# A change to a kernel

A Trainium2 kernel in raw Bass. Each change is traced through the code before it is run; then its result is given, and at the end why.

## The inputs

From the reference program:

~~~python
D_MODEL = 1024
BATCH = 1
SEQ = 512
DEPTH = 2
N_POOL_LAYERS = DEPTH // 2
N_ATTN_LAYERS = DEPTH - N_POOL_LAYERS
POOL_WINDOWS = (2, 4, 8, 16)
N_POOL_GROUPS = len(POOL_WINDOWS)
POOL_GROUP_DIM = D_MODEL // N_POOL_GROUPS
BRANCHES = ((128, 1), (512, 4), (2048, 16))
N_BRANCHES = len(BRANCHES)
HEAD_DIM = 64
N_HEADS = D_MODEL // HEAD_DIM
D_ATTN = N_HEADS * HEAD_DIM
ATTN_BLOCK = 128
D_FF = 2816
CONV_WIDTH = 3
EPS = 1e-6
ADA_SCALE = 0.5
CHUNK = 64
HEAD_DIM_2 = 128
MIX_WIDTH = D_MODEL
RET_WIDTH = MIX_WIDTH // 2
SB_WIDTH = MIX_WIDTH - RET_WIDTH
N_RET_HEADS = RET_WIDTH // HEAD_DIM_2
N_SB_HEADS = SB_WIDTH // HEAD_DIM_2
D_FF_2 = ((8 * D_MODEL // 3 + 255) // 256) * 256
SB_BLOCK = 128
ROPE_BASE = 10000.0
IN_WIDTHS = (RET_WIDTH, RET_WIDTH, RET_WIDTH, RET_WIDTH, SB_WIDTH, SB_WIDTH, SB_WIDTH)
IN_WIDTH = sum(IN_WIDTHS)
IN_SPLITS = tuple(int(c) for c in np.cumsum(IN_WIDTHS)[:-1])
_drawn_inputs = setup_inputs
def setup_inputs(seed=0):
    out = dict(first_inputs(seed))
    for name, value in second_inputs(seed + 1).items():
        if name != "x":
            out[name + "_2"] = value
    return out
def setup_inputs(seed=0):
    import zlib
    import numpy as np
    out = dict(_drawn_inputs(seed))
    spreads = {}
    factors = {'kv_norm_g': 4.282,
     'kv_ada_b': 5.988,
     'ffn_conv_b': 6.619,
     'ret_norm_g_2': 5.876,
     'sb_norm_g_2': 3.352,
     'norm2_g_2': 3.292,
     'final_g_2': 2.865}
    for name, (base, spread) in spreads.items():
        noise = np.random.default_rng([zlib.crc32(name.encode()), seed]).standard_normal(out[name].shape)
        drawn = base * np.exp(spread * noise) if base else spread * noise
        out[name] = __import__('jax').numpy.asarray(drawn.astype(out[name].dtype))
    for name, factor in factors.items():
        out[name] = (out[name] * factor).astype(out[name].dtype)
    return out
~~~

## The kernel

This version passes the check below. Parts that the changes do not touch are left out, as marked.

~~~python
import math
from contextlib import ExitStack
import numpy as np
import concourse.bass as bass
from concourse import mybir
F32 = mybir.dt.float32
F32R = mybir.dt.float32r
ALU = mybir.AluOpType
ACT = mybir.ActivationFunctionType
AX_X = mybir.AxisListType.X
D, S, F, KC, FC, HC = 1024, 512, 2816, 8, 22, 11
NEG = -1.0e30
EPS = 1e-6
SLOT = 2048
WSLOT = HC * 128
GRP = 5
PAIR_TILES = [("w_kv", 0, "k"), ("attn_w_q", 0, "q"), ("w_kv", 1, "k"), ("attn_w_q", 1, "q"), ("w_kv", 2, "k"),
              ("attn_w_q", 2, "q"), ("w_kv", 0, "v"), ("w_kv", 1, "v"), ("w_kv", 2, "v")]
HEADS = [(kind, x) for x in range(4) for kind in "sr"]
HEAD_TILES = {"r": (("k", 4), ("q", 0), ("v", 8), ("g", 12)), "s": (("k", 20), ("q", 16), ("v", 24))}
def plan():
    def ada(name, layer, first, blocks):
        return [("ada", first + i, [(name, layer, 0, KC, b, 1) for b in blocks[i:i + 2]])
                for i in range(0, len(blocks), 2)]
    def pairs(tiles):
        return [("main", None, tiles[i:i + 2]) for i in range(0, len(tiles), 2)]
    def mix(main, side, n=1):
        out, side = [], list(side)
        for m in main:
            out.append(m)
            out += side[:n]
            side = side[n:]
        return out, side
    def square(name, layer, blocks):
        return [(name, layer, 0, KC, n, 1) for n in blocks]
    def ffn(gate, up, down, layer):
        out = []
        for half in range(2):
            for j in range(half * HC, half * HC + HC):
                out.append(("main", None, [(gate[0], layer, 0, KC, gate[1] + j, 1),
                                           (up[0], layer, 0, KC, up[1] + j, 1)]))
            out += [("main", None, [(down, layer, half * HC, HC, n, 1)]) for n in range(8)]
        return out
# ... lines 44 to 59 left out
        for name, g, what in PAIR_TILES:
# ... lines 61 to 71 left out
    return units
def words(tile):
    return tile[3] * tile[5] * 128
COLS = [("ada_b", 96), ("kv_ada_b", 16), ("norm1_g", 16), ("norm2_g", 16), ("pool_scale", 8),
        ("kv_norm_g", 8), ("final_g", 8), ("norm1_g_2", 16), ("norm2_g_2", 16), ("final_g_2", 8),
        ("ret_norm_g_2", 8), ("sb_norm_g_2", 8), ("ffn_conv_w", 132), ("ffn_conv_b", 44)]
COL = {}
NCOL = 0
# ... lines 80 to 82 left out
def slopes():
    def pow2(m):
        start = 2.0 ** (-(2.0 ** -(math.log2(m) - 3)))
        return [start ** (i + 1) for i in range(m)]
    s = np.asarray(pow2(32) + pow2(64)[0::2][:16], dtype=np.float32)
    return (-np.sort(-s)).reshape(3, 16)
# ... lines 89 to 117 left out
    def __init__(self, ns, sem):
        self.ns, self.sem, self.n, self.met = ns, sem, 0, {}
    def wait(self, *tokens):
        for t in tokens:
            if t is None:
                continue
            if isinstance(t, list):
                self.wait(*t)
                continue
            sem, value = t
            if self.met.get(id(sem), 0) < value:
                self.ns.wait_ge(sem, value)
                self.met[id(sem)] = value
    def sig(self, ins):
        ins.then_inc(self.sem, 1)
        self.n += 1
        return (self.sem, self.n)
    def last(self):
        return (self.sem, self.n)
class Slot:
    def __init__(self, sem):
        self.sem, self.n = sem, 0
    def sig(self, ins):
        ins.then_inc(self.sem, 16)
        self.n += 16
        return (self.sem, self.n)
def program(nc, stream, cd, colsd, xt, basd, attd, retd, out):
# ... lines 145 to 148 left out
    SL = slopes()
    top = ExitStack()
    with top:
        def sbuf(name, n, dt=F32, ctx=top):
            return ctx.enter_context(nc.sbuf_tensor(name, [128, n], dt))
        def sem(name):
            return top.enter_context(nc.semaphore(name))
        XT = sbuf("XT", 4096)
        H1H, H1L = sbuf("H1H", 4096, F32R), sbuf("H1L", 4096, F32R)
        RAW = [sbuf(f"RAW{i}", SLOT) for i in range(2)]
        WH = [sbuf(f"WH{i}", WSLOT, F32R) for i in range(3)]
        WL = [sbuf(f"WL{i}", WSLOT, F32R) for i in range(3)]
        SS, SG = sbuf("SS", 512), sbuf("SG", 512)
        CO = sbuf("CO", NCOL)
        MOD = sbuf("MOD", 112)
        AB = sbuf("AB", 40)
        KON = sbuf("KON", 2)
        BAS = sbuf("BAS", 704)
        PS = [top.enter_context(nc.psum_tensor(f"PS{i}", [128, 512], F32)) for i in range(8)]
        free = [None] * 8
        PE, DVE = Engine(nc.tensor, sem("pe")), Engine(nc.vector, sem("dve"))
        SC, PO = Engine(nc.scalar, sem("act")), Engine(nc.gpsimd, sem("pool"))
        SP = Engine(nc.sync, None)
# ... lines 172 to 175 left out
        IDENT, ONES, UNEG, NONES = (BAS[:, 128 * i:128 * i + 128] for i in range(4))
        STRICT = BAS[:, 512:640]
        ONE, EPSC = KON[:, 0:1], KON[:, 1:2]
        top.enter_context(nc.Block())
        def chunk(buf, k):
            return buf[:, 512 * k:512 * k + 512]
        def xk(k):
            return chunk(XT, k)
        def cols(name, i, n):
            return CO[:, COL[name] + i:COL[name] + i + n]
        def col(name, i):
            return cols(name, i, 1)
        def act(out_, in_, fn=ACT.Copy, w=(), **kw):
            SC.wait(*w)
            return SC.sig(nc.scalar.activation(out_, in_, fn, **kw))
        def tt(out_, a, b, op, w=(), e=None):
            e = e or DVE
            e.wait(*w)
            return e.sig(e.ns.tensor_tensor(out_, a, b, op))
        def stt(out_, a, s, b, op0, op1, w=()):
            DVE.wait(*w)
            return DVE.sig(nc.vector.scalar_tensor_tensor(out_, a, s, b, op0, op1))
        def ts(out_, a, s1, s2, op0, op1=None, w=()):
            DVE.wait(*w)
            if op1 is None:
                return DVE.sig(nc.vector.tensor_scalar(out_, a, s1, None, op0))
            return DVE.sig(nc.vector.tensor_scalar(out_, a, s1, s2, op0, op1))
        def mms(items, w=()):
            PE.wait(*w)
            for it in items:
                if len(it) > 5:
                    PE.wait(it[5])
                ins = nc.tensor.matmul(it[0], it[1], it[2], start=it[3], stop=it[4], skip_group_check=True)
            return PE.sig(ins)
        def turn4(bk, srcs, w):
            PE.wait(*w, free[bk], bastok)
            for n, src in enumerate(srcs):
                ins = nc.tensor.transpose(PS[bk][:, 128 * n:128 * n + 128], src, IDENT)
            return PE.sig(ins)
        def table(name):
            nc.scalar.preload_act_table_set(name + "_and_others")
# ... lines 217 to 226 left out
        def load():
            while nload[0] < len(units):
                u = nload[0]
                kind = units[u][0]
                n = order[kind]
                ring = 2 if kind == "main" else 3
                if n >= ring and not ready_at.get((kind, n - ring)):
                    return
                i = n % ring
# ... lines 236 to 244 left out
        def finished(kind):
            ready_at[(kind, seen[kind])] = True
            seen[kind] += 1
            load()
        def ada_unit(u):
            i = place[u]
            first = units[u][1]
            for q in range(2):
                src = AR[i][:, 1024 * q:1024 * q + 1024]
                bias = col("ada_b", first + q) if first < 96 else col("kv_ada_b", first - 96 + q)
                DVE.wait(loaded[u], condtok[0], cotok)
                t = DVE.sig(nc.vector.tensor_tensor_reduce(src, src, COND[:, :], 1.0, bias, ALU.mult, ALU.add,
                                                           MOD[:, first + q:first + q + 1]))
            arafree[i] = modtok[0] = t
            finished("ada")
        def prepare(t):
            while ntile[0] <= t and ntile[0] < len(tiles):
                u, j = tiles[ntile[0]]
                while nunit[0] < u:
                    if units[nunit[0]][0] == "ada":
                        ada_unit(nunit[0])
                    nunit[0] += 1
                spec = units[u][2][j]
                base = sum(words(x) for x in units[u][2][:j])
                n, i, s = words(spec), place[u], ntile[0] % 3
                src = RAW[i][:, base:base + n]
                hi = act(WH[s][:, 0:n], src, w=(loaded[u], wfree[s]))
                e = PO if usepool[0] else DVE
                lo = tt(WL[s][:, 0:n], src, WH[s][:, 0:n].bitcast(F32), ALU.subtract, w=(hi, loaded[u], wfree[s]),
                        e=e)
                wtok[ntile[0]] = lo
                if j == len(units[u][2]) - 1:
                    rawfree[i] = lo
                    nunit[0] = u + 1
                    finished("main")
                ntile[0] += 1
        cur = [0]
        def take(name):
            t = cur[0]
            cur[0] += 1
            u, j = tiles[t]
            assert units[u][2][j][0] == name, (name, units[u][2][j])
            prepare(t)
            prepare(t + ahead[0])
            return t % 3, wtok[t], units[u][2][j]
        ring = [0]
        ALLB = (0, 1, 2, 3, 4, 5, 6)
        def bank(banks=ALLB):
            ring[0] += 1
            return banks[ring[0] % len(banks)]
        def three(bank_ap, s, o, hi, lo, first, last, rt=None):
            wh, wl = WH[s][:, o:o + 128], WL[s][:, o:o + 128]
            return [(bank_ap, wh, hi, first, False, rt), (bank_ap, wh, lo, False, False),
                    (bank_ap, wl, hi, False, last)]
        early_tiles = []
        def tile(name, hl, ready=None, banks=ALLB):
            if early_tiles:
                t, bk, m = early_tiles.pop(0)
                prepare(t + ahead[0])
                return bk, m
            s, tok, spec = take(name)
            bk = bank(banks)
            hi, lo = hl
            items = []
            for k in range(spec[3]):
                items += three(PS[bk][:, :], s, 128 * k, chunk(hi, k), chunk(lo, k), k == 0, k == spec[3] - 1,
                               ready[k] if ready else None)
            m = mms(items, w=(tok, free[bk]))
            wfree[s] = m
            return bk, m
        def group(names, hls, readys, korder=tuple(range(8)), split=4, hooks=(), banks=ALLB):
            t0 = cur[0]
            hooks = dict(hooks)
            prepare(t0 + len(names) - 1)
            got = []
            for n in names:
                t = cur[0]
                cur[0] += 1
                u, j = tiles[t]
                assert units[u][2][j][0] == n
                got.append((t, bank(banks)))
            toks = []
            def part(x, ks):
                t, bk = got[x]
                items = []
                for k in ks:
                    items += three(PS[bk][:, :], t % 3, 128 * k, chunk(hls[x][0], k), chunk(hls[x][1], k),
                                   k == korder[0], k == korder[-1], readys[x][k] if readys[x] else None)
                return mms(items, w=(wtok[t], free[bk]))
            for n, k in enumerate(korder[:split]):
                for x in range(len(names)):
                    part(x, [k])
                if n in hooks:
                    hooks[n]()
            for x in range(len(names)):
                m = part(x, korder[split:])
                wfree[got[x][0] % 3] = m
                early_tiles.append((got[x][0], got[x][1], m))
        def barrier(*others):
            toks = [e.last() for e in (PE, DVE, SC, PO) if e.n]
            for e in (DVE, SC, PO, *others):
                e.wait(*toks)
        ssa, sga = [None], [None]
        sq7 = [None]
        def norm_bufs(ctx, tag):
            names = ["SQ0", "SQ1", "R", "T0", "T1", "T2", "V0", "V1", "V2"]
            b = {n: sbuf(n + tag, 512, F32, ctx) for n in names}
            b.update(SQ=[b["SQ0"], b["SQ1"]], T=[b["T0"], b["T1"], b["T2"]], V=[b["V0"], b["V1"], b["V2"]],
                     sq=[None, None], tf=[None] * 3, vf=[None] * 3, n=0)
            return b
        def add_square(b, k, w, acc=None, state=None, scale=1.0):
            acc, state = acc or SS, state or ssa
            if k == 0:
                state[0] = act(acc[:, :], xk(0), ACT.Square, scale=scale, w=(w, state[0]))
                return
            i = b["n"] % 2 if k < 7 or acc is SG else 1
            b["n"] = i + 1
            t = act(b["SQ"][i][:, :], xk(k), ACT.Square, scale=scale, w=(w, b["sq"][i]))
            if k == 7 and acc is SS:
                sq7[0] = b["sq"][1] = t
                return
            state[0] = b["sq"][i] = tt(acc[:, :], acc[:, :], b["SQ"][i][:, :], ALU.add, w=(t, state[0]))
        def rsqrt_of(bk, out_, scale, w):
            t = free[bk] = act(out_, PS[bk][:, :], ACT.Ln, bias=EPSC, scale=scale, w=(*w, kontok))
            return act(out_, out_, ACT.Exp, scale=-0.5, w=(t,))
        def norm_r(b):
            i = bank()
            mms([(PS[i][:, :], ONES, SS[:, :], True, False)], w=(ssa[0], free[i], bastok))
            m = mms([(PS[i][:, :], ONES, b["SQ"][1][:, :], False, True)], w=(sq7[0],))
            ssa[0] = b["sq"][1] = m
            return rsqrt_of(i, b["R"][:, :], 1.0 / D, (m,))
        def norm_k(b, r, k, outs, w=()):
            i = k % 3
            toks = []
            if outs[0][3] is None:
                hi, lo, gain, _, view = outs[0]
                t = stt(b["T"][i][:, :], xk(k), gain[:, k:k + 1], b["R"][:, :], ALU.mult, ALU.mult,
                        w=(r, *w, b["tf"][i]))
                h = act(view(chunk(hi, k)), b["T"][i][:, :], w=(t,))
                l = tt(view(chunk(lo, k)), b["T"][i][:, :], view(chunk(hi, k)).bitcast(F32), ALU.subtract,
                       w=(t, h), e=PO if k % 2 else DVE)
                b["tf"][i] = l
                return [l]
            t = tt(b["T"][i][:, :], xk(k), b["R"][:, :], ALU.mult, w=(r, *w, b["tf"][i]))
            used = []
            for n, (hi, lo, gain, shift, view) in enumerate(outs):
# ... lines 391 to 400 left out
                l = tt(view(chunk(lo, k)), v[:, :], view(chunk(hi, k)).bitcast(F32), ALU.subtract, w=(t2, h),
                       e=PO if pool else DVE)
                b["vf"][j] = l
                toks.append(l)
                used.append(t2)
            b["tf"][i] = used
            return toks
        def norm_apply(b, r, outs, w=()):
            got = [norm_k(b, r, k, outs, w) for k in range(8)]
            return [[g[n] for g in got] for n in range(len(outs))]
        def plain(ap):
            return ap
        def permuted(ap):
            return ap.rearrange("p (r j) -> p j r", r=4)
        def mod(first, n=8):
            return MOD[:, first:first + n]
        def gains(at, name, i, scale_col, n=8):
            return stt(AB[:, at:at + n], mod(scale_col, n), 1.0, cols(name, i, n), ALU.add, ALU.mult,
                       w=(modtok[0], cotok))
        def residual(n, b, m, bk, gcol=None, square=True, second=False):
            if gcol is None:
                t = tt(xk(n), PS[bk][:, :], xk(n), ALU.add, w=(m,))
            else:
                t = stt(xk(n), PS[bk][:, :], gcol, xk(n), ALU.mult, ALU.add, w=(m,))
            free[bk] = t
            if square:
                add_square(b, n, t)
                if second:
                    add_square(b, n, t, SG, sga, col("final_g", n))
            return t
        def split_out(bk, hi, lo, m, scale, w=()):
            h = act(hi, PS[bk][:, :], scale=scale, w=(m, *w))
            l = stt(lo, PS[bk][:, :], scale, hi.bitcast(F32), ALU.mult, ALU.subtract, w=(h,))
            free[bk] = l
            return l
        H1 = (H1H, H1L)
        early = ExitStack()
        AR += [sbuf(f"AR{i}", SLOT, F32, early) for i in range(3)]
        COND = sbuf("COND", 1024, F32, early)
# ... lines 440 to 453 left out
        r = norm_r(nb)
        usepool[0] = True
        h1 = []
        kb = [0, 1, 2, 3, 4]
        for i in range(4):
            s, tok, spec = take("pool_w_in")
            ta = gains(2 * i, "norm1_g", 2 * i, 8 + 2 * i, 2)
            for k in (2 * i, 2 * i + 1):
                h1 += norm_k(nb, r, k, [(H1H, H1L, AB[:, 0:8], mod(0), plain)], w=(ta,))
            for j in range(2):
                for x in range(GRP):
                    k = 2 * i + j
                    m = mms(three(PS[kb[x]][:, :], s, 128 * (GRP * j + x), chunk(H1H, k), chunk(H1L, k),
                                  k == 0, k == 7, h1[k]), w=(tok, free[kb[x]]))
            wfree[s] = m
        ahead[0] = 2
        pool = ExitStack()
        H2H, H2L = sbuf("H2Ha", 4096, F32R, pool), sbuf("H2La", 4096, F32R, pool)
        U = [sbuf(f"U{i}", 528, F32, pool) for i in range(2)]
        V = [[sbuf(f"V{i}{j}", 528, F32, pool) for i in range(2)] for j in range(2)]
        tz = None
        for t_ in (*U, *V[0], *V[1]):
            tz = DVE.sig(nc.vector.memset(t_[:, 0:16], 0.0))
        ufree, vfree, h2 = [None, None], [None, None], [None] * 8
        def pooled(n, bk, m):
            g, i = n // 2, n % 2
            e = PO if i else DVE
            u = U[i]
            t = free[bk] = act(u[:, 16:528], PS[bk][:, :], w=(m, ufree[i], tz))
            src, sh, dst = u, 1, 0
            e.wait(vfree[i])
            for _ in range(g + 1):
# ... lines 486 to 491 left out
                    w=(t1, bastok))
            t3 = tt(p[:, 16:16 + sh], p[:, 16:16 + sh], u[:, 16:16 + sh], ALU.subtract, w=(t2,))
            ufree[i] = t3
            hh = act(chunk(H2H, n), p[:, 16:528], w=(t3,))
            h2[n] = vfree[i] = tt(chunk(H2L, n), p[:, 16:528], chunk(H2H, n).bitcast(F32), ALU.subtract,
                                  w=(t3, hh), e=e)
        for x in range(GRP):
            pooled(8 - GRP + x, kb[x], m)
        for n in range(8 - GRP):
            bk, m = tile("pool_w_in", H1, h1, banks=(5, 6))
            pooled(n, bk, m)
        gfree = PE.last()
        h1 = [None] * 8
        for d in range(2):
            s, tok, _ = take("pool_w_grp")
            for g in range(4):
                bk = bank()
                items = []
                for i in range(2):
                    c = 2 * g + i
                    items += three(PS[bk][:, :], s, 128 * c, chunk(H2H, c), chunk(H2L, c), i == 0, i == 1, h2[c])
                m = mms(items, w=(tok, free[bk]))
                n = 2 * g + d
                h1[n] = split_out(bk, chunk(H1H, n), chunk(H1L, n), m, col("pool_scale", n), w=(gfree,))
            wfree[s] = m
        for n in range(8):
            bk, m = tile("pool_w_out", H1, h1)
            residual(n, nb, m, bk, MOD[:, 16 + n:17 + n])
        pool.close()
        barrier()
        def ffn(tag, b, ctx, names, h, conv, gate, second=False):
            GH, GL = sbuf(f"GH{tag}", HC * 512, F32R, ctx), sbuf(f"GL{tag}", HC * 512, F32R, ctx)
            Y = [sbuf(f"Y{tag}{i}", 512, F32, ctx) for i in range(2)]
            SI = [sbuf(f"SI{tag}{i}", 512, F32, ctx) for i in range(2)]
            gfree = None
            gt = [None, None]
            na, nv, nd = names
            group([na, nv, na], [H1] * 3, [h] * 3)
            for half in range(2):
                ready = []
                for jj in range(HC):
                    j, i = half * HC + jj, jj % 2
                    ba, ma = tile(na, H1)
                    if conv is not None:
                        cw = [col("ffn_conv_w", conv * 66 + q * 22 + j) for q in range(3)]
                        y = act(Y[i][:, :], PS[ba][:, :], ACT.Identity, scale=cw[2],
# ... lines 538 to 542 left out
                    else:
                        si = free[ba] = act(SI[i][:, :], PS[ba][:, :], ACT.Silu, w=(ma, gt[i]))
                    bv, mv = tile(nv, H1)
                    g = free[bv] = tt(SI[i][:, :], SI[i][:, :], PS[bv][:, :], ALU.mult, w=(mv, si))
                    g1 = act(chunk(GH, jj), SI[i][:, :], w=(g, gfree))
                    g2 = tt(chunk(GL, jj), SI[i][:, :], chunk(GH, jj).bitcast(F32), ALU.subtract, w=(g1,))
                    gt[i] = g2
                    ready.append(g2)
                if half:
                    table("natural_log_exp")
                for n in range(8):
                    bk, m = tile(nd, (GH, GL), ready)
                    gfree = m
                    residual(n, b, m, bk, None if gate is None else MOD[:, gate + n:gate + n + 1],
                             square=half == 1, second=second)
        prepare(cur[0] + 2)
        ta = gains(8, "norm2_g", 0, 32)
        r = norm_r(nb)
# ... lines 561 to 563 left out
        usepool[0] = False
        prepare(cur[0] + 2)
        ta1 = gains(16, "norm1_g", 8, 48 + 8)
        takv = gains(24, "kv_norm_g", 0, 96 + 8)
# ... lines 568 to 573 left out
        H2H, H2L = sbuf("H2Hb", 4096, F32R, att), sbuf("H2Lb", 4096, F32R, att)
        H2 = (H2H, H2L)
        ATT = sbuf("ATT", 1152, F32, att)
        QT = [sbuf(f"QT{i}", 1536, F32, att) for i in range(2)]
        KT = [sbuf(f"KT{i}", 1536, F32, att) for i in range(2)]
        VV = [sbuf(f"VV{i}", 1536, F32, att) for i in range(2)]
        OT = sbuf("OT", 4096, F32, att)
        VF = sbuf("VF", 512, F32, att)
        STAT = sbuf("STAT", 16, F32, att)
# ... lines 583 to 585 left out
        hq, hkv = norm_apply(nb, rsave, [(H1H, H1L, AB[:, 16:24], mod(48), permuted),
                                         (H2H, H2L, AB[:, 24:32], mod(96), permuted)], w=(ta1, takv, PE.last()))
        SP.wait(PE.last(), DVE.last(), SC.last(), PO.last())
        atok = s_att.sig(nc.sync.dma_start(ATT[:, :], attd))
        subtok = [DVE.last(), SC.last(), PO.last()]
        sub.close()
        SB = [sbuf(f"SB{i}", 1536, F32, att) for i in range(2)]
        PT = [sbuf(f"PT{i}", 1536, F32, att) for i in range(2)]
        used, vtok, defer = {}, [None], []
        qkvtok = {}
        group(["w_kv", "attn_w_q", "w_kv"], [H2, H1, H2], [hkv, hq, hkv], banks=(0, 1, 2))
        def project(t):
            p, x = t // 9, t % 9
            i = p % 2
            name, g, what = PAIR_TILES[x]
            bk, m = tile(name, H1 if what == "q" else H2, banks=(0, 1))
            while defer:
                defer.pop(0)()
            if what == "v":
                tv = free[bk] = act(VF[:, :], PS[bk][:, :], w=(m, vtok[0]))
                def rest():
                    m2 = vtok[0] = turn4(5, [VF[:, 128 * q:128 * q + 128] for q in range(4)], (tv,))
                    qkvtok[p] = free[5] = act(chunk(VV[i], g), PS[5][:, :], w=(m2, used.get(p - 2)))
                defer.append(rest)
            else:
                dst = (QT if what == "q" else KT)[i]
                qkvtok[p] = free[bk] = act(chunk(dst, g), PS[bk][:, :], scale=0.125 if what == "q" else 1.0,
                                           w=(m, used.get(p - 2)))
        sbfree, ptfree = [subtok, subtok], [subtok, subtok]
        stok, ttok, otok = {}, {}, {}
        def scores(p, r_):
            i, n = p % 2, (4 * p + r_) % 2
            sb = SB[n]
            tok = []
            for hh in range(2):
                head = 2 * p + hh
                po = slice(64 * hh, 64 * hh + 64)
                q = [QT[i][po, 512 * g + 128 * r_:512 * g + 128 * r_ + 128] for g in range(3)]
                m0 = mms([(PS[2 + hh][:, :], q[0], KT[i][po, 0:512], True, True)], w=(free[2 + hh], qkvtok[p]))
                m1 = mms([(PS[4][:, 256 * hh + 128 * g - 128:256 * hh + 128 * g], q[g],
                           KT[i][po, 512 * g + 128 * r_:512 * g + 128 * r_ + 128], hh == 0 and g == 1, True)
                          for g in (1, 2)], w=(free[4],) if hh == 0 else (tok[0][1],))
                tok.append((m0, m1))
            for hh in range(2):
                head = 2 * p + hh
                m0, m1 = tok[hh]
                o = 768 * hh
                free[2 + hh] = stt(sb[:, o:o + 512], ATT[:, 128 * (3 - r_):128 * (3 - r_) + 512],
                                   float(SL[0][head]), PS[2 + hh][:, :], ALU.mult, ALU.add,
                                   w=(m0, sbfree[n], atok))
                DVE.wait(tok[1][1])
                for g in (1, 2):
                    t1 = stt(sb[:, o + 384 + 128 * g:o + 512 + 128 * g], ATT[:, 768 + 128 * g:896 + 128 * g],
                             float(SL[g][head]), PS[4][:, 256 * hh + 128 * g - 128:256 * hh + 128 * g],
                             ALU.mult, ALU.add)
                z = 8 * n + 4 * hh
                DVE.wait(t1)
                t2 = DVE.sig(nc.vector.tensor_reduce(STAT[:, z:z + 1], sb[:, o:o + 768], AX_X, ALU.max))
                t3 = ts(STAT[:, z + 1:z + 2], STAT[:, z:z + 1], -1.0, None, ALU.mult, w=(t2,))
                stok[(p, r_, hh)] = act(sb[:, o:o + 768], sb[:, o:o + 768], ACT.Exp, bias=STAT[:, z + 1:z + 2],
                                        scale=1.0, accum_out=STAT[:, z + 2:z + 3], w=(t3,))
            free[4] = t1
        def norms(p, r_):
            n = (4 * p + r_) % 2
            for hh in range(2):
                z, o = 8 * n + 4 * hh, 768 * hh
                DVE.wait(stok[(p, r_, hh)])
                t = DVE.sig(nc.vector.reciprocal(STAT[:, z + 3:z + 4], STAT[:, z + 2:z + 3]))
                stok[(p, r_, hh)] = ts(SB[n][:, o:o + 768], SB[n][:, o:o + 768], STAT[:, z + 3:z + 4], None,
                                       ALU.mult, w=(t,))
        def transposes(p, r_):
            n = (4 * p + r_) % 2
            sb, pt = SB[n], PT[n]
            w = (stok[(p, r_, 0)], stok[(p, r_, 1)])
            got = []
            for c in range(3):
                bk = 6 + (3 * (4 * p + r_) + c) % 2 if p < 7 else 7
                m = turn4(bk, [sb[:, 512 * c + 128 * q:512 * c + 128 * q + 128] for q in range(4)], w)
                if c == 1:
                    DVE.wait(m, ptfree[n])
                    t = DVE.sig(nc.vector.tensor_copy(chunk(pt, c), PS[bk][:, :]))
                else:
                    t = act(chunk(pt, c), PS[bk][:, :], w=(m, ptfree[n]))
                free[bk] = t
                got.append(t)
            sbfree[n] = m
            ttok[(p, r_)] = got
        def values(p, r_):
            i, n = p % 2, (4 * p + r_) % 2
            pt = PT[n]
            PE.wait(ttok[(p, r_)], free[5])
            for c in range(6):
                g, kt = (0, c) if c < 4 else (c - 3, r_)
                for hh in range(2):
                    v = VV[i][:, 512 * g + 128 * kt + 64 * hh:512 * g + 128 * kt + 64 * hh + 64]
                    ins = nc.tensor.matmul(PS[5][64 * hh:64 * hh + 64, 0:128], v,
                                           pt[:, 768 * hh + 128 * c:768 * hh + 128 * c + 128],
                                           start=c == 0, stop=c == 5, skip_group_check=True)
            m = ptfree[n] = PE.sig(ins)
            if r_ == 3:
                used[p] = m
            free[5] = otok[p] = act(OT[:, 512 * p + 128 * r_:512 * p + 128 * r_ + 128], PS[5][:, 0:128], w=(m,))
        events = []
        for g in range(32):
            at = 9 * (g // 4 + 1) + 2.25 * (g % 4)
            events += [(at + 0.6, g, scores), (at + 2.2, g, norms), (at + 3.3, g, transposes), (at + 4.9, g, values)]
        events.sort(key=lambda e: (e[0], e[1]))
        def run_events(until):
            while events and events[0][0] <= until:
                _, g, fn = events.pop(0)
                fn(g // 4, g % 4)
        for t in range(72):
            run_events(t)
            project(t)
        while defer:
            defer.pop(0)()
        hfree = PE.last()
        oready = [None] * 8
        def natural(ap):
            return ap.rearrange("p (j r) -> p j r", r=4)
        def out_split(k, e):
            src = chunk(OT, k).rearrange("p (r j) -> p j r", r=4)
            t = act(natural(chunk(H1H, k)), src, w=(otok[k], hfree))
            oready[k] = tt(natural(chunk(H1L, k)), src, natural(chunk(H1H, k).bitcast(F32)), ALU.subtract,
                           w=(t, otok[k], hfree), e=e)
        run_events(74.7)
        for k in range(7):
            out_split(k, PO if k % 2 else DVE)
        hooks = {}
        for n in range(7):
            hooks[n] = (lambda n=n: run_events(75.6 + n * 1.5 if n < 6 else 1000))
        def last_hook():
            run_events(1000)
            out_split(7, DVE)
        hooks[6] = last_hook
        group(["attn_w_o"] * 3, [H1] * 3, [oready] * 3, split=7, hooks=hooks.items(), banks=(0, 1, 6))
        barrier()
        att.close()
        lay = ExitStack()
        nb = norm_bufs(lay, "c")
        for n in range(8):
            bk, m = tile("attn_w_o", H1, oready)
            residual(n, nb, m, bk, MOD[:, 64 + n:65 + n])
        prepare(cur[0] + 2)
        r = norm_r(nb)
        table("silu")
        (h,) = norm_apply(nb, r, [(H1H, H1L, AB[:, 32:40], mod(48 + 24), plain)], w=(PE.last(),))
        ffn("b", nb, lay, ("ffn_w_up", "ffn_w_up", "ffn_w_down"), h, 1, 48 + 40, second=True)
        prepare(cur[0] + 2)
        r = norm_r(nb)
        i = bank()
        m = mms([(PS[i][:, :], ONES, SG[:, :], True, True)], w=(sga[0], free[i]))
        T0, T1 = nb["T"][0], nb["T"][1]
        t = tt(T0[:, :], nb["R"][:, :], PS[i][:, :], ALU.mult, w=(r, m))
# ... lines 740 to 743 left out
        for k in range(8):
            xt_.append(stt(xk(k), xk(k), col("final_g", k), nb["R"][:, :], ALU.mult, ALU.mult, w=(r,)))
        barrier()
        lay.close()
        for l in range(2):
            lay = ExitStack()
            H2H, H2L = sbuf(f"H2Hc{l}", 4096, F32R, lay), sbuf(f"H2Lc{l}", 4096, F32R, lay)
            H2 = (H2H, H2L)
            nb = norm_bufs(lay, f"d{l}")
            if l == 0:
# ... lines 754 to 758 left out
            (hx,) = norm_apply(nb, r, [(H1H, H1L, cols("norm1_g_2", 8 * l, 8), None, plain)], w=(PE.last(),))
            group(["w_in_2"] * 3, [H1] * 3, [hx] * 3, banks=(0, 1, 2))
            RT = sbuf(f"RT{l}", 3072, F32, lay)
            DEC = [RT[:, 512 * i:512 * i + 512] for i in range(4)]
            COS, SIN = RT[:, 2048:2560], RT[:, 2560:3072]
            Q = [sbuf(f"Q{l}{i}", 512, F32, lay) for i in range(3)]
            K = [sbuf(f"K{l}{i}", 512, F32, lay) for i in range(3)]
            G = [sbuf(f"G{l}{i}", 512, F32, lay) for i in range(2)]
            W = [sbuf(f"W{l}{i}", 512, F32, lay) for i in range(3)]
            VR = sbuf(f"VR{l}", 512, F32, lay)
            TMP = [sbuf(f"TMP{l}{i}", 512, F32, lay) for i in range(2)]
            AA = sbuf(f"AA{l}", 1280, F32, lay)
            SPL = sbuf(f"SPL{l}", 1280, F32, lay)
            OBS = [sbuf(f"OB{l}{i}", 512, F32, lay) for i in range(2)]
            OCS = [sbuf(f"OC{l}{i}", 512, F32, lay) for i in range(2)]
            SP.wait(PE.last(), DVE.last(), SC.last(), PO.last())
            rtok = s_ret.sig(nc.sync.dma_start(RT[:, :], retd))
            tok = {}
            tmpfree = {"k": None, "q": None}
            OFF = [0, 512, 896, 1152]
            WID = [512, 384, 256, 128]
            SBK = [(2, 0), (3, 0), (4, 0), (3, 384)]
            LBK = [(5, 0), (6, 0), (7, 0), (6, 384)]
            mixed = [None] * 8
            defer = []
            jobs = [(n, what) for n in range(8) for what, _ in HEAD_TILES[HEADS[n][0]]]
            def proj(t_):
                n, what = jobs[t_]
                kind, x = HEADS[n]
                i = n % 3
                done = tok.get(("used", n - 3))
                bk, m = tile("w_in_2", H1, banks=(0, 1))
                while defer:
                    defer.pop(0)()
                if what in "kq" and kind == "r":
                    dst = (K if what == "k" else Q)[i]
                    tp = TMP[0 if what == "k" else 1]
                    s1 = act(tp[0:64, :], PS[bk][64:128, :], w=(m, tmpfree[what]))
                    s2 = act(tp[64:128, :], PS[bk][0:64, :])
                    c1 = free[bk] = tt(dst[:, :], PS[bk][:, :], COS, ALU.mult, w=(s2, done, rtok))
                    c2 = tt(tp[:, :], tp[:, :], SIN, ALU.mult, w=(s1, s2, rtok), e=PO)
                    t = tmpfree[what] = tt(dst[:, :], dst[:, :], tp[:, :], ALU.add, w=(c1, c2), e=PO)
                elif what in "kq":
                    dst = (K if what == "k" else Q)[i]
# ... lines 803 to 809 left out
                    def rest():
                        m2 = tok["vr"] = turn4(7, [VR[:, 128 * q:128 * q + 128] for q in range(4)], (tv,))
                        tok[("v", n)] = free[7] = act(W[i][:, :], PS[7][:, :], w=(m2, done))
# ... lines 813 to 815 left out
            def products(n):
                i = n % 3
                for x in range(4):
                    b_, c0 = SBK[x]
                    m = mms([(PS[b_][:, c0:c0 + WID[x]], K[i][:, 128 * x:128 * x + 128],
                              Q[i][:, 128 * x:512], c0 == 0, True)], w=(free[b_], tok[n]))
                    tok[("z", x)] = m
                return m
            def weighted(n, ready, bk):
                i = n % 3
                its = [(PS[bk][:, 128 * x:512], W[i][:, 128 * x:128 * x + 128], AA[:, OFF[x]:OFF[x] + WID[x]],
                        x == 0, x == 3, ready[x]) for x in range(4)]
                m = mms(its, w=(free[bk], tok[("v", n)]))
                tok["aa"] = tok[("used", n)] = m
                return m
            def r1(n):
                products(n)
                ready = []
                for y in range(4):
                    b_, c0 = SBK[y]
                    t = tt(AA[:, OFF[y]:OFF[y] + WID[y]], PS[b_][:, c0:c0 + WID[y]],
                           DEC[HEADS[n][1]][:, 0:WID[y]], ALU.mult, w=(tok[("z", 3)], rtok, tok.get("aa")))
                    free[b_] = t
                    ready.append(t)
                tok[("rd", n)] = ready
            def r2(n):
                m = weighted(n, tok[("rd", n)], 5)
                tok[("o", n)] = free[5] = act(OBS[1][:, :], PS[5][:, :], w=(m, tok.get("ob1")))
            def r3(n):
                OB, OC = OBS[1], OCS[1]
                m = mms([(PS[6][:, :], ONES, OB[:, :], True, True)], w=(tok[("o", n)], free[6]))
                t = free[6] = stt(OB[:, :], PS[6][:, :], -1.0 / 128, OB[:, :], ALU.mult, ALU.add,
                                  w=(m, tok[("o", n)]))
                tok[("q", n)] = act(OC[:, :], OB[:, :], ACT.Square, w=(t, tok.get("oc1")))
            def s1(n):
                products(n)
                parts, ts_ = [], []
                for y in range(4):
                    b_, c0 = SBK[y]
                    a_ = AA[:, OFF[y]:OFF[y] + WID[y]]
                    ts_.append(act(a_, PS[b_][:, c0:c0 + WID[y]], ACT.Abs, w=(tok[("z", 3)], tok.get("aa"))))
                zt = ts_[3]
                for y in range(4):
# ... lines 859 to 866 left out
                    t = tt(s_[:, 0:128], s_[:, 0:128], STRICT, ALU.mult, w=(t,))
                    parts.append(t)
                tok[("parts", n)] = parts
            def s2(n):
                parts = tok[("parts", n)]
                ready = []
                ms = []
                for y in (3, 2, 1, 0):
                    b_, c0 = LBK[y]
                    its = []
                    for j in range(y, 4):
                        its.append((PS[b_][:, c0 + 128 * (j - y):c0 + WID[y]], UNEG if j == y else NONES,
                                    SPL[:, OFF[j]:OFF[j] + WID[j]], j == y and y != 1, j == 3, parts[j]))
                    ms.append(mms(its, w=(free[b_],)))
                tok["sp"] = ms[3]
                ms = ms[::-1]
                for y in (3, 2, 1, 0):
# ... lines 884 to 887 left out
                    t = act(a_, a_, ACT.Exp, w=(t,))
                    ready.append(tt(a_[:, 0:128], a_[:, 0:128], STRICT, ALU.mult, w=(t,)))
                tok[("rd", n)] = ready[::-1]
            def s3(n):
                m = weighted(n, tok[("rd", n)], 2)
                tok[("o", n)] = t = free[2] = act(OBS[0][:, :], PS[2][:, :], w=(m, tok.get("ob0")))
                tok[("q", n)] = act(OCS[0][:, :], OBS[0][:, :], ACT.Square, w=(t, tok.get("oc0")))
            def finish(n):
# ... lines 896 to 898 left out
                OB, OC, bk = OBS[i], OCS[i], 6 if kind == "r" else 7
                m = mms([(PS[bk][:, :], ONES, OC[:, :], True, True)], w=(tok[("q", n)], free[bk]))
                q1 = free[bk] = act(OC[:, :], PS[bk][:, :], ACT.Ln, bias=EPSC, scale=1.0 / 128, w=(m,))
                q2 = act(OC[:, :], OC[:, :], ACT.Exp, scale=-0.5, w=(q1,))
# ... lines 903 to 911 left out
            def gate_silu(n):
                table("silu")
                g = G[HEADS[n][1] % 2]
                tok[("gs", n)] = act(g[:, :], g[:, :], ACT.Silu, w=(tok[("g", n)],))
                table("natural_log_exp")
            events = []
            for x in range(4):
                a, b = 7 * x + 3, 7 * x + 7
                events += [(a + 0.5, 2 * x, s1), (a + 2.5, 2 * x, s2), (a + 3.8, 2 * x, s3), (a + 5, 2 * x, finish),
                           (b + 0.5, 2 * x + 1, r1), (b + 0.6, 2 * x + 1, gate_silu), (b + 1.5, 2 * x + 1, r2),
                           (b + 2.3, 2 * x + 1, r3), (b + 3.2, 2 * x + 1, finish)]
            events.sort(key=lambda e: (e[0], e[1]))
            def run_ev(until, events=events):
                while events and events[0][0] <= until:
                    _, n, fn = events.pop(0)
                    fn(n)
            for t_ in range(28):
                run_ev(t_)
                proj(t_)
            while defer:
                defer.pop(0)()
            run_ev(28.6)
            order_ = (4, 0, 5, 1, 6, 2, 7, 3)
            hooks = {1: lambda: run_ev(29.9), 3: lambda: run_ev(30.5), 5: lambda: run_ev(1000)}
            group(["w_out_2"] * 3, [H2] * 3, [mixed] * 3, korder=order_, split=7, hooks=hooks.items(),
                  banks=(0, 1, 3))
            for n in range(8):
                bk, m = tile("w_out_2", H2, mixed)
                residual(n, nb, m, bk)
            prepare(cur[0] + 2)
            r = norm_r(nb)
            table("silu")
            (h,) = norm_apply(nb, r, [(H1H, H1L, cols("norm2_g_2", 8 * l, 8), None, plain)], w=(PE.last(),))
            barrier()
            lay.close()
            lay = ExitStack()
            nb = norm_bufs(lay, f"e{l}")
            ffn(f"d{l}", nb, lay, ("w_gate_2", "w_up_2", "w_down_2"), h, None, None)
            prepare(cur[0] + 2)
            r = norm_r(nb)
            if l == 0:
# ... lines 953 to 959 left out
            lay.close()
        SP.wait(otk, PE.last(), DVE.last(), SC.last(), PO.last())
def lay_out(inputs):
    parts = []
    for unit, _, tiles in plan():
        block = []
        for name, layer, k0, kn, n, nn in tiles:
            m = inputs[name] if layer is None else inputs[name][layer]
            if name == "pool_w_grp":
                m = m.reshape(1024, 256)
            b = m[128 * k0:128 * (k0 + kn), 128 * n:128 * (n + nn)]
            if unit == "ada":
                block.append(b.T)
            else:
                block.append(b.reshape(kn, 128, nn * 128).transpose(1, 0, 2).reshape(128, -1))
        parts.append(np.concatenate(block, axis=1).reshape(-1))
    stream = np.concatenate(parts)
    cols = np.concatenate([np.ascontiguousarray(inputs[n]).reshape(-1, 128).T for n, _ in COLS], axis=1)
    assert cols.shape == (128, NCOL)
    return stream, np.ascontiguousarray(inputs["c"][0]), np.ascontiguousarray(cols), np.ascontiguousarray(inputs["x"][0].T)
def kernel(**inputs):
    import concourse.bacc as _bacc
    from concourse.bass_utils import run_bass_kernel_spmd as _run
    ins = {k: np.asarray(v) for k, v in inputs.items()}
    stream, c, cols, xt = lay_out(ins)
    base, att, ret = tables()
    arrays = {"stream": stream, "c": c, "cols": cols, "xt": xt, "base": base, "att": att, "ret": ret}
    nc = _bacc.Bacc("TRN2", target_bir_lowering=False, num_devices=1, dynamic_dma_scratch_size=1024)
    args = [nc.dram_tensor(n, a.shape, F32, kind="ExternalInput").ap() for n, a in arrays.items()]
    y = nc.dram_tensor("y", (D, S), F32, kind="ExternalOutput").ap()
# ... lines 990 to 993 left out
~~~

## The check

Each version is built for the chip and then run in the instruction-level simulator with its race detector on. The run must end, and the outputs must be finite and agree with the reference within bounds. A version can fail by a data race, a semaphore race, a deadlock, NaN or inf, wrong values, a read of memory that it has not written, or a refusal by the build. The simulator fills memory that was never written with NaN and refuses most reads of bytes that still belong to an earlier tile.

## Change 1, to the kernel above

~~~diff
--- before.py
+++ after.py
@@ -297,16 +297,22 @@
             return [(bank_ap, wh, hi, first, False, rt), (bank_ap, wh, lo, False, False),
                     (bank_ap, wl, hi, False, last)]
         early_tiles = []
-        def tile(name, hl, ready=None, banks=ALLB):
+        def tile(name, hl, ready=None, banks=ALLB, middle=None):
             if early_tiles:
                 t, bk, m = early_tiles.pop(0)
                 prepare(t + ahead[0])
+                if middle:
+                    middle()
                 return bk, m
             s, tok, spec = take(name)
             bk = bank(banks)
             hi, lo = hl
             items = []
             for k in range(spec[3]):
+                if k == 4 and middle:
+                    mms(items, w=(tok, free[bk]))
+                    items = []
+                    middle()
                 items += three(PS[bk][:, :], s, 128 * k, chunk(hi, k), chunk(lo, k), k == 0, k == spec[3] - 1,
                                ready[k] if ready else None)
             m = mms(items, w=(tok, free[bk]))
@@ -334,12 +340,13 @@
             for n, k in enumerate(korder[:split]):
                 for x in range(len(names)):
                     part(x, [k])
-                if n in hooks:
-                    hooks[n]()
+                    if 3 * n + x in hooks:
+                        hooks[3 * n + x]()
             for x in range(len(names)):
                 m = part(x, korder[split:])
                 wfree[got[x][0] % 3] = m
                 early_tiles.append((got[x][0], got[x][1], m))
+                prepare(t0 + 3 + x)
         def barrier(*others):
             toks = [e.last() for e in (PE, DVE, SC, PO) if e.n]
             for e in (DVE, SC, PO, *others):
@@ -466,7 +473,10 @@
                     m = mms(three(PS[kb[x]][:, :], s, 128 * (GRP * j + x), chunk(H1H, k), chunk(H1L, k),
                                   k == 0, k == 7, h1[k]), w=(tok, free[kb[x]]))
             wfree[s] = m
+            if i < 3:
+                prepare(cur[0])
         ahead[0] = 2
+        prepare(cur[0] + 1)
         pool = ExitStack()
         H2H, H2L = sbuf("H2Ha", 4096, F32R, pool), sbuf("H2La", 4096, F32R, pool)
         U = [sbuf(f"U{i}", 528, F32, pool) for i in range(2)]
@@ -504,7 +514,7 @@
         h1 = [None] * 8
         for d in range(2):
             s, tok, _ = take("pool_w_grp")
-            for g in range(4):
+            for g in (3, 2, 0, 1):
                 bk = bank()
                 items = []
                 for i in range(2):
@@ -598,9 +608,11 @@
             p, x = t // 9, t % 9
             i = p % 2
             name, g, what = PAIR_TILES[x]
-            bk, m = tile(name, H1 if what == "q" else H2, banks=(0, 1))
-            while defer:
-                defer.pop(0)()
+            def middle():
+                while defer:
+                    defer.pop(0)()
+                run_events(t + 0.5)
+            bk, m = tile(name, H1 if what == "q" else H2, banks=(0, 1), middle=middle)
             if what == "v":
                 tv = free[bk] = act(VF[:, :], PS[bk][:, :], w=(m, vtok[0]))
                 def rest():
@@ -656,11 +668,11 @@
         def transposes(p, r_):
             n = (4 * p + r_) % 2
             sb, pt = SB[n], PT[n]
-            w = (stok[(p, r_, 0)], stok[(p, r_, 1)])
-            got = []
-            for c in range(3):
+            got = ttok[(p, r_)] = []
+            def third(c):
                 bk = 6 + (3 * (4 * p + r_) + c) % 2 if p < 7 else 7
-                m = turn4(bk, [sb[:, 512 * c + 128 * q:512 * c + 128 * q + 128] for q in range(4)], w)
+                m = turn4(bk, [sb[:, 512 * c + 128 * q:512 * c + 128 * q + 128] for q in range(4)],
+                          (stok[(p, r_, 0)], stok[(p, r_, 1)]))
                 if c == 1:
                     DVE.wait(m, ptfree[n])
                     t = DVE.sig(nc.vector.tensor_copy(chunk(pt, c), PS[bk][:, :]))
@@ -668,8 +680,13 @@
                     t = act(chunk(pt, c), PS[bk][:, :], w=(m, ptfree[n]))
                 free[bk] = t
                 got.append(t)
-            sbfree[n] = m
-            ttok[(p, r_)] = got
+                sbfree[n] = m
+            third(0)
+            if p < 7:
+                third(1)
+            else:
+                defer.append(lambda: third(1))
+            defer.append(lambda: third(2))
         def values(p, r_):
             i, n = p % 2, (4 * p + r_) % 2
             pt = PT[n]
@@ -687,11 +704,11 @@
             free[5] = otok[p] = act(OT[:, 512 * p + 128 * r_:512 * p + 128 * r_ + 128], PS[5][:, 0:128], w=(m,))
         events = []
         for g in range(32):
-            at = 9 * (g // 4 + 1) + 2.25 * (g % 4)
-            events += [(at + 0.6, g, scores), (at + 2.2, g, norms), (at + 3.3, g, transposes), (at + 4.9, g, values)]
+            at = 9 * (g // 4 + 1) + (0, 2, 4, 7)[g % 4]
+            events += [(at + 0.1, g, scores), (at + 1.5, g, norms), (at + 2, g, transposes), (at + 3, g, values)]
         events.sort(key=lambda e: (e[0], e[1]))
         def run_events(until):
-            while events and events[0][0] <= until:
+            while events and events[0][0] <= until + 0.2:
                 _, g, fn = events.pop(0)
                 fn(g // 4, g % 4)
         for t in range(72):
@@ -708,17 +725,28 @@
             t = act(natural(chunk(H1H, k)), src, w=(otok[k], hfree))
             oready[k] = tt(natural(chunk(H1L, k)), src, natural(chunk(H1H, k).bitcast(F32)), ALU.subtract,
                            w=(t, otok[k], hfree), e=e)
-        run_events(74.7)
+        run_events(72)
         for k in range(7):
             out_split(k, PO if k % 2 else DVE)
-        hooks = {}
-        for n in range(7):
-            hooks[n] = (lambda n=n: run_events(75.6 + n * 1.5 if n < 6 else 1000))
+        steps = [(0, norms), (1, scores), (1, norms), (0, transposes), (0, None), (0, None), (2, scores),
+                 (0, values), (2, norms), (1, transposes), (1, None), (1, None), (3, scores), (1, values),
+                 (3, norms), (2, transposes), (2, None), (2, None), (2, values), (3, transposes), (3, None),
+                 (3, None), (3, values)]
+        events.clear()
+        def step():
+            r_, fn = steps.pop(0)
+            if fn is None:
+                defer.pop(0)()
+            else:
+                fn(7, r_)
+        def hook():
+            step()
         def last_hook():
-            run_events(1000)
+            while steps:
+                step()
             out_split(7, DVE)
-        hooks[6] = last_hook
-        group(["attn_w_o"] * 3, [H1] * 3, [oready] * 3, split=7, hooks=hooks.items(), banks=(0, 1, 6))
+        group(["attn_w_o"] * 3, [H1] * 3, [oready] * 3, split=7, hooks=[(n, hook if n < 20 else last_hook) for n in range(21)],
+              banks=(0, 1, 6))
         barrier()
         att.close()
         lay = ExitStack()
@@ -932,7 +960,7 @@
                 defer.pop(0)()
             run_ev(28.6)
             order_ = (4, 0, 5, 1, 6, 2, 7, 3)
-            hooks = {1: lambda: run_ev(29.9), 3: lambda: run_ev(30.5), 5: lambda: run_ev(1000)}
+            hooks = {5: lambda: run_ev(29.9), 11: lambda: run_ev(30.5), 17: lambda: run_ev(1000)}
             group(["w_out_2"] * 3, [H2] * 3, [mixed] * 3, korder=order_, split=7, hooks=hooks.items(),
                   banks=(0, 1, 3))
             for n in range(8):
~~~

### Trace

1. The hunks, in order.
- `tile` gains `middle`, called after k = 3 (group split into two `mms`) or on the early path; PE tokens, banks 0/1.
- `group`: hooks are keyed `3 * n + x`; adds `prepare(t0 + 3 + x)`; `WH`/`WL` slots, `wfree`.
- `pool_w_in`: adds `prepare(cur[0])` and `prepare(cur[0] + 1)`; `WH`/`WL`.
- `pool_w_grp`: g order (3, 2, 0, 1); ring banks, `H1H`/`H1L` chunks.
- `project`: the `defer` flush moves into `middle`, which also calls `run_events(t + 0.5)`; `VF`, `VV`, bank 5.
- `transposes`: split into `third(c)`, partly deferred; `SB`, `PT`, banks 6/7, `sbfree`, `ttok`.
- Event times change; `run_events` reaches `until + 0.2`.
- Tail: `run_events(72)`, a fixed `steps` list for p = 7, `events.clear()`, 21 hooks; `OT`, `otok`.
- `w_out_2` hooks rekeyed to 5, 11, 17.

2. Split group in `tile`. The first `mms` carries `start` at k = 0 and waits `tok, free[bk]`; the second carries `stop` at k = 7. Does `middle` clear this bank's written-bits? The projection uses `banks=(0, 1)`, and the events use banks 2 to 7, so the open group is untouched. `middle` calls no `prepare`, so slot `s` is not rewritten before `wfree[s] = m`.

3. Added `prepare` calls. In `group`, tile `t0 + 3 + x` takes slot `(t0 + 3 + x) % 3`, the slot of `got[x]`. Its `wfree` was set to `m` two lines earlier, and `hi` and `lo` both wait `wfree[s]`. In the `pool_w_in` loop, counting from its first tile, `prepare(cur[0])` at i = 2 prepares tile 3 in tile 0's slot, whose `wfree` was set at i = 0. After the loop, tiles 4 and 5 take the slots of tiles 1 and 2, both released. The body of `load` and the first value of `ahead` are left out.

4. `pool_w_grp` order. All eight `h2[c]` exist before the loop, and each `split_out` waits `gfree`. `wfree[s] = m` is the last matmul signal in either order. The Trainium skill, "PSUM — Partial Sum Buffer", states that matmuls start and complete in program order, so the last `m` covers the earlier ones.

5. `w_out_2` hooks. The old key n fired after x = 2 of row n. 3·1+2 = 5, 3·3+2 = 11 and 3·5+2 = 17 are the same points, so the trace is unchanged.

6. Steady schedule, with T = 9(p+1). `run_events(t)` reaches t + 0.2, and `middle` reaches t + 0.7.
- r = 0: scores T+0.1, norms T+1.5, transposes T+2, values T+3.
- r = 1: T+2.1, T+3.5, T+4, T+5.
- r = 2: T+4.1, T+5.5, T+6, T+7.
- r = 3: T+7.1, T+8.5, T+9, T+10.

The deferred `third(2)` runs in the `middle` of the tile that follows its transposes, so `got` holds three tokens when `values` waits on it. Is `SB[n]` overwritten early? `scores(p, 2)` at T+4.1 waits `sbfree[0]` from `third(2)` inside tile T+2; `scores(p+1, 1)` at T+11.1 waits the one from tile T+9. `PT[n]` copies wait `ptfree[n]` from `values` two rounds back, for example T+6 against T+3.

7. Q, K and V in that schedule. At T+0.1 the last V `rest` is still deferred, but `qkvtok[p]` is a later ScalarE signal than all q and k copies, which is what `scores` reads. That `rest` runs in the `middle` of tile T, before `values` at T+3, which waits `free[5]`. `KT[i]` is rewritten at tile T+9 with `used.get(p - 2)` still None. The copy waits its own `m`, a matmul issued after those of `scores(p, 3)` at T+7.1, which closes the hazard. The `VF` write waits `vtok[0]`, refreshed in `middle` just before.

8. The end of the loop. For g = 27 (p = 6, r = 3), `at = 9 * 7 + 7 = 70`: scores 70.1, norms 71.5, transposes 72, values 73. The last `middle` (t = 71) reaches 71.7. Then `while defer` empties the queue and `run_events(72)` reaches 72.2. It runs `transposes(6, 3)`, with `third(0)` on bank 7 and `third(1)` on bank 6, and `third(2)` deferred, and then `scores(7, 0)` at 72.1. Does `values(6, 3)` ever run? Its time 73 exceeds 72.2. `events.clear()` drops it, and `step` only calls `fn(7, r_)`. It is never traced.

9. Who writes `OT`? The only printed writer is the last line of `values`: `act(OT[:, 512 * p + 128 * r_:512 * p + 128 * r_ + 128], PS[5][:, 0:128], ...)`. For p = 6, r = 3 that is columns 3456 to 3583. `out_split(6, DVE)` follows directly and reads `chunk(OT, 6)`, columns 3072 to 3583. `otok[6]` exists from `values(6, 2)` at time 70, so Python raises nothing and the wait is met. `t = act(natural(chunk(H1H, k)), src, ...)` therefore reads 128 columns, 512 bytes per partition, never written under the name `OT`. `OT` is allocated in `att`, after `pool.close()` released earlier tensors. The bytes are either an earlier tensor's or untouched. This read happens on every schedule.

10. The rest of the tail. `defer` starts with the leftover `third(2)` of (6, 3), so every `None` step is one behind. After `(0, transposes)` the two pops run (6, 3) c = 2 and (7, 0) c = 1. `values(7, 0)` then reads chunk 2 of `PT[0]` still holding (6, 2) data, which gives wrong values. The late (6, 3) transpose reads `SB[1]` after `scores(7, 1)` and `norms(7, 1)` have been traced onto it. It waits `stok[(6, 3, hh)]` and `free[7]`, neither of which covers the VectorE scaling in `norms(7, 1)`, so this is an unordered pair. There are 8 `None` steps against 9 queued entries, so no pop meets an empty list. 20 hooks take 20 of the 23 steps, and `last_hook` takes three and sets `oready[7]` before the k = 7 parts. Every wait names a token traced earlier, so no cycle forms.

11. Which comes first? The racing transpose waits `free[7]`, the ScalarE copy from `third(0)` of (7, 0). That copy is queued on ScalarE behind the `act` of `out_split(6)`, and the same skill page gives ScalarE's queue as strict FIFO. The `OT` read of step 9 is therefore met before the race and before the stale `PT` read.

12. Weighing. Steps 2 to 7 close on printed lines, and nothing printed should stop the build. The first fault, certain on every schedule, is the read of `OT[:, 3456:3584]` in `out_split(6)`, caused by the dropped `values(6, 3)`. The `SB[1]` race ranks second and the wrong values for p = 7 third. The forecast is a refused read of memory the kernel has not written.

Verdict before the run: it reads memory that it has not written, or goes out of bounds (chance of passing: 2 in 100).

### Result

The version read memory that it had not written, or went out of bounds.

~~~text
RuntimeError: Attempt to read data for sbuf tensor OT (id: 60) accessed memory that's potentially conflicting with
  - GLa (line 153, 
~~~

## Trying a fix

Steps 8 and 9 found it. `OT` in the message is the tensor whose columns 3456 to 3583 `values(6, 3)` never writes; `GLa`, an earlier tile from `ffn`, still owns those bytes. The message is cut inside the `GLa` entry, after line 153. Step 10's leftover `third(2)` needs flushing too.

~~~diff
--- before.py
+++ after.py
@@ -727,4 +727,7 @@
                            w=(t, otok[k], hfree), e=e)
         run_events(72)
+        while defer:
+            defer.pop(0)()
+        run_events(73)
         for k in range(7):
             out_split(k, PO if k % 2 else DVE)
~~~

The flush runs `third(2)` of (6, 3), so `ttok[(6, 3)]` holds three tokens. `run_events(73)` reaches 73.2, which takes `values(6, 3)` at 73 but not `norms(7, 0)` at 73.5. `OT` is then complete before `out_split(6)`. The queue starts empty, so the 8 `None` steps match the 8 entries of p = 7, and `scores(7, 1)` waits the right `sbfree[1]`. No space is added. The remaining risk is a later fault in code not yet reached. Chance of passing: 88 in 100.

The patched version passed the check.

The run confirms that the flush and `run_events(73)` cure the fault; the patched version was not run on a chip. It sets the copies of `third(2)` and `values(6, 3)` on ScalarE ahead of `out_split(0)` to `out_split(5)`, which do not need them; the kernel before the change had them there too. The forecast's "`OT` is then complete before `out_split(6)`" is false: only chunks 0 to 6 are, and `step` later writes chunk 7.

## Why change 1 failed

The rule that decides is the simulator's: it refuses most reads of bytes that still belong to an earlier tile, the one in `out_split(6)` among them, so the bytes that it reads must first be written under the tensor's own name. A met wait does not replace that write, since `otok[6]` came from `values(6, 2)`.

Before the change `values(6, 3)` fell at 74.65, inside `run_events(74.7)`.

On a chip nothing refuses the read: stale bytes would enter `attn_w_o` as attention output for heads 12 and 13 (not run).

The trace in hindsight. Step 8 decided it, and step 9 carried it to the right columns. The counts hold: 23 steps, and 8 `None` steps against 9 queued entries, which the patched version's flush brings to 8 against 8.

The result settles step 9's doubt: the bytes belonged to an earlier tensor. It also shows that no left-out line fills those bytes beforehand. Step 3 rested on the left-out `load` and first value of `ahead`; the patched version leaves those `prepare` calls unchanged and passes. The `SB[1]` race and stale `PT[0]` read of step 10 follow from the code, but no run showed them.

To carry over. When event times change and a timed queue is cut off and replaced by a hand-written list, compute the times of the last groups against the cut-off, list what is still in `events` and `defer` at that point, and check that every column read next has a traced writer.
